# A change to a kernel

A Trainium2 kernel in raw Bass. Each change is traced through the code before it is run; then its result is given, and at the end why.

## The inputs

From the reference program:

~~~python
D_MODEL = 2048
BATCH = 1
SEQ = 512
DEPTH = 2
GRID_W = 64
CTX_LEN = 256
HEAD_DIM = 128
HALF_DIM = HEAD_DIM // 2
AXIS_FREQS = HEAD_DIM // 4
ROPE_THETA = 10000.0
N_HEADS_A = 8
N_KV_A = 2
N_HEADS_B = 8
N_KV_B = 2
G_A = N_HEADS_A // N_KV_A
G_B = N_HEADS_B // N_KV_B
Q_BLOCK = 128
WINDOW = 128
BAND = Q_BLOCK + 2 * WINDOW
ATTN_SCALE = HEAD_DIM ** -0.5
NEG_INF = -1e30
Q_W = (N_HEADS_A + N_HEADS_B) * HEAD_DIM
KV_A_W = N_KV_A * HEAD_DIM
KV_B_W = N_KV_B * HEAD_DIM
KV_W = 2 * KV_A_W + 2 * KV_B_W
ATTN_WIDTH = Q_W
EVEN_IN = Q_W + KV_W + ATTN_WIDTH
POOL_WIDTH = D_MODEL
POOL_SIZES = (2, 4, 8, 16)
N_POOL_GROUPS = len(POOL_SIZES)
POOL_GROUP = POOL_WIDTH // N_POOL_GROUPS
ODD_IN = 2 * POOL_WIDTH
EPS = 1e-6
N_EVEN = (DEPTH + 1) // 2
N_ODD = DEPTH // 2
DEPTH_2 = 1
SB_HEADS = D_MODEL // (2 * HEAD_DIM)
RET_HEADS = D_MODEL // (2 * HEAD_DIM)
SB_WIDTH = SB_HEADS * HEAD_DIM
RET_WIDTH = RET_HEADS * HEAD_DIM
MIX_WIDTH = SB_WIDTH + RET_WIDTH
RET_CHUNK = 128
def setup_inputs(seed=0):
    out = dict(first_inputs(seed))
    for name, value in second_inputs(seed + 1).items():
        if name != "x":
            out[name + "_2"] = value
    return out
def setup_inputs(seed=0):
    import zlib
    import numpy as np
    out = dict(_drawn_inputs(seed))
    spreads = {}
    factors = {'ev_pre_g': 2.772,
     'ev_post_g': 3.002,
     'ev_q_norm': 8.0,
     'ev_k_norm': 8.0,
     'ev_sink': 8.0,
     'od_post_g': 3.659,
     'norm_gain_2': 4.48,
     'sb_q_gain_2': 8.0,
     'sb_k_gain_2': 8.0,
     'ret_norm_gain_2': 8.0}
    for name, (base, spread) in spreads.items():
        noise = np.random.default_rng([zlib.crc32(name.encode()), seed]).standard_normal(out[name].shape)
        drawn = base * np.exp(spread * noise) if base else spread * noise
        out[name] = __import__('jax').numpy.asarray(drawn.astype(out[name].dtype))
    for name, factor in factors.items():
        out[name] = (out[name] * factor).astype(out[name].dtype)
    return out
~~~

## The kernel

This version passes the check below. Parts that the changes do not touch are left out, as marked.

~~~python
from contextlib import ExitStack
import concourse.bass as bass
from concourse import mybir
F32 = mybir.dt.float32
F32R = mybir.dt.float32r
ALU = mybir.AluOpType
ACT = mybir.ActivationFunctionType
AX_X = mybir.AxisListType.X
P = 128
D = 2048
KT = 16
SEQ = 512
# ... lines 13 to 31 left out
    def up(self, *keys, by=1):
        self.n += by
        for k in keys:
            self.value[k] = self.n
        return self.sem, by
class Count:
    def then_inc(self, sem, by):
        return self
# ... lines 40 to 46 left out
    def wait_ge(self, sig, key):
        if self.real:
            v = sig.value[key]
            if v > self.past.get(sig.sem.name, 0):
                self.o.wait_ge(sig.sem, v)
                self.past[sig.sem.name] = v
# ... lines 53 to 55 left out
def build(nc, ctx, T, out):
# ... lines 57 to 61 left out
    def place(name, shape, dt, at=None):
# ... lines 63 to 65 left out
        if at is None:
            at = top[0]
# ... lines 68 to 71 left out
    HLO, _ = place("HLO", [P, KT, SEQ], F32R)
    Y, y0 = place("Y", [P, KT, SEQ], F32)
    CT, _ = place("CT", [P, KT, CTX], F32, y0)
    CLO, _ = place("CLO", [P, KT, CTX], F32R, y0)
    CHI, _ = place("CHI", [P, KT, CTX], F32R, y0 + 4 * KT * CTX)
    XN = [place(f"XN{i}", [P, D], F32, h0 + 4 * i * D)[0] for i in range(6)]
    LATE = [place(f"LATE{i}", [P, 4, 256], F32, h0 + 4 * SEQ * (KT + 8 + 2 * i))[0] for i in range(4)]
    NR, NS = 3, 3
    RAW = [place(f"RAW{i}", [P, 4, 256], F32)[0] for i in range(NR)]
    WHI = [place(f"WHI{i}", [P, 4, 256], F32R)[0] for i in range(NS)]
    WLO = [place(f"WLO{i}", [P, 4, 256], F32R)[0] for i in range(NS)]
    MRAW, MWIDE = [], []
    for i in range(2):
        tile, at = place(f"MRAW{i}", [P, 4, 256], F32)
        MRAW.append(tile)
        MWIDE.append(place(f"MWIDE{i}", [P, 2, 512], F32, at)[0])
    MACC, _ = place("MACC", [P, 512], F32)
    d0 = top[0]
    SQ2 = [place(f"SQ{i}", [P, SEQ], F32)[0] for i in range(2)]
    TM, _ = place("TM", [P, SEQ], F32)
    TY, _ = place("TY", [P, SEQ], F32)
    TT_, _ = place("TT", [P, SEQ], F32)
    DUMP, _ = place("DUMP", [P, D], F32, d0)
    RB, _ = place("RB", [P, 6, P], F32, d0 - 2048)
    IDN, _ = place("IDN", [P, P], F32)
    ONE, _ = place("ONE", [P, P], F32)
    CS, _ = place("CS", [P, SEQ], F32)
    SN, _ = place("SN", [P, SEQ], F32)
    MK, _ = place("MK", [P, 3, P], F32)
    COL, _ = place("COL", [P, 304], F32)
    MOD, _ = place("MOD", [P, 3, 48], F32)
    MODX, _ = place("MODX", [P, 32], F32)
    SC, _ = place("SC", [P, 48], F32)
    SM, _ = place("SM", [P, 64], F32)
# ... lines 106 to 125 left out
    YSQ = [scratch(f"YSQ{i}", [P, SEQ], F32, 32 * K1 + i * 2 * K1) for i in range(2)]
    XY = [scratch(f"XY{i}", [P, SEQ], F32, 36 * K1 + i * 2 * K1) for i in range(2)]
    SUMS = [scratch(f"SUM{i}", [P, SEQ], F32, 40 * K1 + i * 2 * K1) for i in range(3)]
    XR = scratch("XR", [P, KT, SEQ], F32, 0)
# ... lines 130 to 147 left out
    SQ4 = SQ2 + [TM, TT_]
# ... lines 149 to 152 left out
    def bank(name, n=512):
        return ctx.enter_context(nc.psum_tensor(name, [P, n], F32))
    G = [[bank("G0"), bank("G1")], [bank("G2"), bank("G3")]]
    S = bank("S", 1024)
    TB = bank("TB")
# ... lines 158 to 164 left out
    back = [sig(f"back{i}") for i in range(4)]
# ... lines 166 to 171 left out
    p_col, p_xt, p_stat, p_row, p_cols, p_gemm, p_red, p_score, p_turn, p_pv = on_chip(
        "p_col", "p_xt", "p_stat", "p_row", "p_cols", "p_gemm", "p_red", "p_score", "p_turn", "p_pv")
    p_z, p_cum, p_sv, p_out = on_chip("p_z", "p_cum", "p_sv", "p_out")
    a_intro, a_whi, a_xt, a_sq, a_rs, a_row, a_h, a_ev, a_exp, a_turn, a_silu, a_sqy = on_chip(
        "a_intro", "a_whi", "a_xt", "a_sq", "a_rs", "a_row", "a_h", "a_ev", "a_exp", "a_turn", "a_silu", "a_sqy")
    a_ph, a_st, a_out, a_sum = on_chip("a_ph", "a_st", "a_out", "a_sum")
    v_intro, v_wlo, v_xt, v_rs, v_xn, v_cols, v_h, v_acc, v_msum, v_mod, v_nr, v_sm, v_gate, v_silu = on_chip(
        "v_intro", "v_wlo", "v_xt", "v_rs", "v_xn", "v_cols", "v_h", "v_acc", "v_msum", "v_mod", "v_nr", "v_sm", "v_gate",
        "v_silu")
    v_ysp, v_ux, v_tile, v_pool, v_res, v_st, v_out, v_xy = on_chip(
        "v_ysp", "v_ux", "v_tile", "v_pool", "v_res", "v_st", "v_out", "v_xy")
    g_sum, g_ux, g_pad, g_pool = on_chip("g_sum", "g_ux", "g_pad", "g_pool")
    XS = nc.dram_tensor("x_spill", [P, KT, SEQ], F32)
    MUL, ADD, SUB, MAX, MIN = ALU.mult, ALU.add, ALU.subtract, ALU.max, ALU.min
# ... lines 186 to 221 left out
    chunks = [c for u in units for c in u]
# ... lines 223 to 233 left out
    for i, slot in enumerate(job_slot):
        job_before.append(last_in.get(slot))
        last_in[slot] = i
    mod_jobs = ([(T["ev_mod_w"][0], nb, 0, 0, 160) for nb in range(8, 12)]
# ... lines 238 to 247 stand in the diff
        return h // 4 if h < 8 else 2 + (h - 8) // 4
    def score_jobs(h, qt):
        if not banded(h):
            return 0, [(j, j * P) for j in range(6)]
        t0, t1 = max(0, qt - 1), min(3, qt + 1)
        n = t1 - t0 + 1
        lo = 512 - n * P
        return lo, [(t0 + j, lo + j * P) for j in range(n)] + [(4, 512), (5, 640)]
    def pooled_in(g):
        return 2 if g % 2 == 0 else 1
    def make_plan():
# ... lines 259 to 261 left out
        at = {"load": 0, "split": 0, "use": 0, "unit": 0, "pair": 0, "heads": False}
# ... lines 263 to 265 left out
        def put(*stage):
            todo.append(stage)
        def load_next():
            if at["load"] < len(chunks):
                put("load", at["load"])
                at["load"] += 1
        def split_next():
            put("split", at["split"])
            at["split"] += 1
            load_next()
# ... lines 276 to 287 left out
        def unit(work, quiet=False):
# ... lines 289 to 292 left out
            for c in range(n):
                i = at["use"]
                at["use"] += 1
                while at["split"] <= i:
                    split_next()
                work(u, i, c, c == n - 1)
                if not at["heads"]:
                    reduce_pending()
                while at["split"] < min(i + NS, len(chunks)):
                    split_next()
# ... lines 303 to 305 left out
        def gemm(kind, layer, quiet=False):
            pair = at["pair"] % 2
            gated(pair)
            def work(u, i, c, last):
                for nt in range(2):
                    for jj in range(2):
                        put("mm", kind, layer, u, i, c, nt, jj, pair, last)
                        step(background)
            return unit(work, quiet), pair
        def gemm_dual(layer, tiles):
            first = at["pair"] % 2
            gated(0)
            gated(1)
# ... lines 319 to 334 stand in the diff
            return u, first
        def gemm_two(layer, tail):
            first = at["pair"] % 2
            gated(first)
            def work(u, i, c, last):
                uu, k0 = TWO[c]
                pair = (first + uu) % 2
# ... lines 342 to 345 left out
                for nt in range(2):
                    for jj in range(2):
                        put("mm2", "y", layer, u, i, uu, k0, nt, jj, pair)
                        step(background)
            return unit(work), first
        def gemm_tok(layer, tiles, pair):
            def work(u, i, c, last):
                for t in range(tiles):
                    put("mt", layer, u, i, c, t, pair, last, t == tiles - 1)
# ... lines 355 to 385 left out
        def prologue():
# ... lines 387 to 393 left out
            ready, near = [], []
# ... lines 395 to 451 left out
        for nt in range(2):
# ... lines 453 to 458 left out
        u, pair = gemm("hc", 1)
        finish(task)
        for nt in range(2):
# ... lines 462 to 464 left out
        pair = at["pair"] % 2
# ... lines 466 to 550 left out
        def project_out(layer, h_unit):
# ... lines 552 to 559 left out
            u, first = gemm_two(layer, tail)
            for uu in range(2):
                for nt in range(2):
                    put("o_copy", layer, 2 * uu + nt, (first + uu) % 2, nt, u, (u, "two", uu, nt))
            more = products(layer, range(4), 3)
            for uu in range(2, 8):
                if layer == 3:
                    if uu % 2 == 0:
                        background.append(write_out(uu // 2 - 1))
                else:
                    background.append(more)
                u, pair = gemm("y", layer, uu == 7 and layer < 3)
                if layer == 1 and uu < 6:
                    step([mods])
                finish(more)
# ... lines 575 to 581 stand in the diff
            for k in tiles:
                for _ in range(apart):
                    yield
                put("o_more", layer, k)
                if k == 13:
                    for _ in range(7):
                        yield
# ... lines 589 to 598 stand in the diff
                        put("x_keep", layer, k // 4)
                    put("tile", layer, k, h_unit)
                    if k > 2:
                        yield
                        yield
            return gemm_dual(layer, tiles())
# ... lines 605 to 608 left out
        at["heads"] = False
# ... lines 610 to 640 left out
        for g in range(4):
            if g == 0:
                u, first = first_unit
# ... lines 644 to 731 left out
        for n in range(8):
            for x, what in enumerate("qk"):
                if n == 0:
                    u, first = first_unit
# ... lines 736 to 791 left out
    def level_of(g, level):
        lo, hi, cur, sh = 1, 544, 1, 1
        for _ in range(level):
            lo, hi, cur, sh = lo + sh, hi - sh, 3 - cur, 2 * sh
# ... lines 796 to 825 left out
    def pool_program(e):
        def add(o, a, b):
            return e.o.tensor_tensor(o, a, b, ADD)
        def scratch_free(layer):
            if layer == 1:
                e.wait_ge(p_pv, 15)
            elif layer == 2:
                e.wait_ge(p_gemm, ("mix", 3))
                e.wait_ge(v_pool, (3, "lo", 3))
# ... lines 835 to 841 left out
        for stage, *a in plan:
            if stage == "x_spill":
# ... lines 844 to 848 left out
                e.o.dma_start(XS.ap()[:, 4 * q:4 * q + 4, :], XR[:, 4 * q:4 * q + 4, :]).then_inc(
                    *spill.up((1, q), *([1] if q == 3 else []), by=16))
            elif stage == "x_back":
# ... lines 852 to 854 left out
                e.o.dma_start(XR[:, 4 * q:4 * q + 4, :], XS.ap()[:, 4 * q:4 * q + 4, :]).then_inc(
                    *back[q].up(layer, by=16))
            elif stage == "o_copy":
                layer, k, pair, nt, u, done = a
                if layer < 3 and 0 < k < 14:
                    e.wait_ge(a_sqy, (layer, k))
                    if k > 1:
                        e.wait_ge(g_sum, (layer, k - 1))
# ... lines 863 to 884 stand in the diff
                g, = a
                e.wait_ge(g_ux, (1, 15))
                if g:
                    e.wait_ge(v_pool, (g - 1, "rc"))
                e.o.dma_start(RC[:, :], T["t_rcnt"][g]).then_inc(*rcd.up(g, by=16))
            elif stage == "pool_level":
                g, level = a
                cur, nxt, lo, hi, sh = level_of(g, level)
                if level:
                    e.wait_ge(g_pool, (g, level - 1))
                else:
                    e.wait_ge(v_pool, (g, "pairs"))
# ... lines 897 to 903 stand in the diff
            elif stage == "decay":
                h, = a
                if h == 8:
                    e.wait_ge(p_sv, (7, "end"))
# ... lines 908 to 920 left out
        for i in range(len(chunks) - NR, len(chunks)):
# ... lines 922 to 925 left out
    def act_program(e):
# ... lines 927 to 930 left out
        def af(o, i, fn, bias=0.0, scale=1.0):
            return e.o.activation(o, i, fn, bias=bias, scale=scale)
# ... lines 933 to 960 left out
        for stage, *a in plan:
# ... lines 962 to 1062 left out
            elif stage == "softmax":
                h, qt, n = a
                lo, jobs = score_jobs(h, qt)
# ... lines 1066 to 1089 left out
            elif stage == "silu_a":
# ... lines 1091 to 1095 left out
                af(t, G[pair][nt][:, :], ACT.Abs).then_inc(*a_silu.up((layer, k, 1)))
                e.wait_ge(a_silu, (layer, k, 1))
                af(t, t, ACT.Exp, 0.0, -1.0).then_inc(*a_silu.up((layer, k, 2)))
                e.wait_ge(a_silu, (layer, k, 2))
                af(t, t, ACT.Ln, 1.0).then_inc(*a_silu.up((layer, k, 3)))
                sq[0] = v_silu, (layer, k)
            elif stage == "silu_b":
                layer, k, pair, nt, u = a
                e.wait_ge(v_silu, (layer, k, "log"))
                af(SQ2[0][:, :], SQ2[0][:, :], ACT.Exp).then_inc(*a_silu.up((layer, k, 4)))
            elif stage == "y_split":
                layer, k, hu = a
                e.wait_ge(v_gate, (layer, k))
                e.wait_ge(p_gemm, first_chunk[hu] + k // 4)
                cp(HHI[:, k, :], Y[:, k, :]).then_inc(*a_h.up(("y", layer, k)))
            elif stage == "o_copy":
                layer, k, pair, nt, u, done = a
                if layer < 3:
                    e.wait_ge(p_gemm, done)
# ... lines 1115 to 1123 left out
                        e.wait_ge(v_ysp, (layer, 15))
                    t = SQ4[k % 4] if k else SUMS[0]
                    af(t[:, :], G[pair][nt][:, :], ACT.Square).then_inc(*a_sqy.up((layer, k)))
                    if k and k % 4 < 2:
# ... lines 1128 to 1137 stand in the diff
                else:
                    scratch_free(layer)
                t = YSQ[k % 2] if k else SUMS[2]
                af(t[:, :], Y[:, k, :], ACT.Square).then_inc(*a_sq.up(("e", layer, k)))
            elif stage == "o_rstd":
                layer, = a
                e.wait_ge(v_rs, (("o", layer), 1))
                af(COL[:, 4:8], COL[:, 0:4], ACT.Ln).then_inc(*a_rs.up((("o", layer), 1)))
                e.wait_ge(a_rs, (("o", layer), 1))
                af(COL[:, 4:8], COL[:, 4:8], ACT.Exp, 0.0, -0.5).then_inc(*a_rs.up((("o", layer), 2)))
            elif stage == "n_rstd":
                layer, = a
                e.wait_ge(v_rs, (("n", layer), "sum"))
                af(COL[:, 24:28], NORM2, ACT.Ln, SM[:, 50:51], 1.0 / D).then_inc(*a_rs.up((("n", layer), 1)))
                e.wait_ge(a_rs, (("n", layer), 1))
                af(COL[:, 24:28], COL[:, 24:28], ACT.Exp, 0.0, -0.5).then_inc(*a_rs.up((("n", layer), 2)))
            elif stage == "tile":
                layer, k, hu = a
                e.wait_ge(p_gemm, (hu, 1))
                for j in (k, k + 1):
                    e.wait_ge(v_tile, (layer, j, "scaled"))
                    e.o.activation(HHI[:, j, :], SQ2[j % 2][:, :], ACT.Identity,
                                   bias=MOD[:, layer - 1, j:j + 1]).then_inc(*a_h.up(("t", layer, j)))
                    sq[j % 2] = v_tile, (layer, j)
            elif stage == "u_copy":
                g, j, pair, nt, done = a
                e.wait_ge(p_gemm, done)
                e.wait_ge(g_pad, 2)
                if g:
                    e.wait_ge(v_pool, (g - 1, "lo", 3))
                cp(UP[0][:, j, 16:528], G[pair][nt][:, :]).then_inc(*a_ev.up(("u", g, j)))
            elif stage == "pool_split":
                g, j = a
                e.wait_ge(v_pool, (g, "mean"))
                if g:
                    e.wait_ge(p_gemm, ("mix", g - 1))
                cp(PHI[:, j, :], UP[pooled_in(g)][:, j, 16:528]).then_inc(*a_ph.up((g, j)))
# ... lines 1175 to 1181 stand in the diff
                e.wait_ge(p_gemm, done)
                if n >= 2:
                    e.wait_ge(p_sv, (2 * n - 3, "end"))
                cp((Q2 if what == "q" else K2)[n % 2][:, nt, :], G[pair][nt][:, :]).then_inc(
                    *a_ev.up((what + "3", 2 * n + nt)))
            elif stage == "v3_copy":
                n, i, pair, u = a
                e.wait_ge(p_gemm, (u, 1))
                if n >= 2:
                    e.wait_ge(p_sv, (2 * n - 3, "end"))
                cp(V2[n % 2][:, 2 * i:2 * i + 2, :], G[pair][i][:, :].rearrange("p (t n) -> p t n", t=2)).then_inc(
                    *a_ev.up(("v3", n, i)))
# ... lines 1194 to 1196 left out
            elif stage == "st_z":
# ... lines 1198 to 1203 left out
                af(ta, z, ACT.Abs).then_inc(*a_st.up((h, kt, 1)))
                e.wait_ge(a_st, (h, kt, 1))
                af(ta, ta, ACT.Exp, 0.0, -1.0).then_inc(*a_st.up((h, kt, 2)))
                e.wait_ge(a_st, (h, kt, 2))
                af(ta, ta, ACT.Ln, 1.0).then_inc(*a_st.up((h, kt, 3)))
# ... lines 1209 to 1211 left out
                cp(SPH[:, OFF[kt]:OFF[kt] + n], TA[1][:, c0:SEQ]).then_inc(*a_st.up((h, kt, "hi")))
# ... lines 1213 to 1249 left out
    def dve_program(e):
        sq = [None, None]
        turned = None
        def tt(o, a, b, op):
            return e.o.tensor_tensor(o, a, b, op)
        def ts(o, a, s1, s2, op0, op1=None):
            return e.o.tensor_scalar(o, a, s1, s2, op0, op1) if op1 else e.o.tensor_scalar(o, a, s1, None, op0)
        def stt(o, a, s, b, op0, op1):
            return e.o.scalar_tensor_tensor(out=o, in0=a, scalar=s, in1=b, op0=op0, op1=op1)
# ... lines 1259 to 1282 left out
        for stage, *a in plan:
# ... lines 1284 to 1385 left out
            elif stage == "nr_apply":
                key, = a
                what, h = key
                t, n, gain = rows_of(key)
# ... lines 1390 to 1431 left out
            elif stage == "score":
                h, qt = a
                lo, jobs = score_jobs(h, qt)
# ... lines 1435 to 1441 left out
            elif stage == "softmax":
                h, qt, n = a
                lo, jobs = score_jobs(h, qt)
# ... lines 1445 to 1470 left out
            elif stage == "silu_a":
# ... lines 1472 to 1474 left out
                stt(t, G[pair][nt][:, :], 0.0, t, MIN, SUB).then_inc(*v_silu.up((layer, k, "log")))
                sq[0] = v_silu, (layer, k)
            elif stage == "silu_b":
# ... lines 1478 to 1480 left out
                if layer == 1:
                    e.wait_ge(p_gemm, (2, 1))
# ... lines 1483 to 1485 left out
                if layer == 2:
                    stt(Y[:, k, :], z, COL[:, 128 + k:129 + k], t, MUL, MUL).then_inc(*v_silu.up((layer, k)))
                else:
                    tt(Y[:, k, :], z, t, MUL).then_inc(*v_silu.up((layer, k)))
            elif stage == "gate_gain":
                layer, = a
                e.wait_ge(v_mod, (3, 15)[layer - 1])
                g = MOD[:, layer - 1, 32:48]
                tt(g, g, COL[:, 32 + 32 * layer:48 + 32 * layer], MUL).then_inc(*v_intro.up(("gate", layer)))
            elif stage == "y_split":
                layer, k, hu = a
                e.wait_ge(a_h, ("y", layer, k))
                tt(HLO[:, k, :], Y[:, k, :], f(HHI[:, k, :]), SUB).then_inc(*v_ysp.up((layer, k)))
            elif stage == "o_copy":
                layer, k, pair, nt, u, done = a
                if layer == 3:
                    e.wait_ge(p_gemm, done)
                    e.wait_ge(v_mod, 27)
                    e.wait_ge(v_ysp, (3, 15))
                    e.wait_ge(back[k // 4], 3)
                    stt(Y[:, k, :], G[pair][nt][:, :], MOD[:, 2, 32 + k:33 + k], XR[:, k, :], MUL, ADD).then_inc(
# ... lines 1507 to 1514 stand in the diff
                    e.wait_ge(v_xy, (layer, k - 2, "xy"))
                elif layer == 1:
                    e.wait_ge(p_pv, 15)
                else:
                    e.wait_ge(p_gemm, ("mix", 3))
                    e.wait_ge(v_pool, (3, "lo", 3))
                t = XY[k % 2] if k else SUMS[1]
                tt(t[:, :], Y[:, k, :], XR[:, k, :], MUL).then_inc(*v_xy.up((layer, k)))
                if 0 < k < 14:
                    e.wait_ge(a_sq, ("e", layer, k))
                    if k > 1:
                        e.wait_ge(v_xy, (layer, k - 1, "yy"))
                    tt(SUMS[2][:, :], SUMS[2][:, :], YSQ[k % 2][:, :], ADD).then_inc(*v_xy.up((layer, k, "yy")))
                    e.wait_ge(v_xy, (layer, k))
                    tt(SUMS[1][:, :], SUMS[1][:, :], t[:, :], ADD).then_inc(*v_xy.up((layer, k, "xy")))
# ... lines 1530 to 1535 stand in the diff
                tt(t, y, y, MUL).then_inc(*v_rs.up((("o", layer), 2)))
                e.wait_ge(v_rs, (("o", layer), 2))
                stt(t, t, -0.5, m, MUL, MUL).then_inc(*v_rs.up((("o", layer), 3)))
                e.wait_ge(v_rs, (("o", layer), 3))
                stt(ROOT1, t, 1.5, y, ADD, MUL).then_inc(*v_rs.up((("o", layer), 4)))
            elif stage == "n_rstd":
                layer, = a
                m, y, t = COL[:, 20:24], COL[:, 24:28], COL[:, 28:32]
                e.wait_ge(p_stat, ("m", layer))
                e.wait_ge(v_rs, (("o", layer - 1), 4))
                tt(t, S[:, 520:524], ROOT1, MUL).then_inc(*v_rs.up((("n", layer), "yy")))
                e.wait_ge(v_rs, (("n", layer), "yy"))
                stt(t, S[:, 516:520], 2.0, t, MUL, ADD).then_inc(*v_rs.up((("n", layer), "xy")))
                e.wait_ge(v_rs, (("n", layer), "xy"))
                tt(t, t, ROOT1, MUL).then_inc(*v_rs.up((("n", layer), "added")))
                e.wait_ge(v_rs, (("n", layer), "added"))
                tt(NORM2, NORM2, t, ADD).then_inc(*v_rs.up((("n", layer), "total")))
# ... lines 1553 to 1555 left out
                ts(m, NORM2, 1.0 / D, EPS, MUL, ADD).then_inc(*v_rs.up((("n", layer), 1)))
                e.wait_ge(a_rs, (("n", layer), 2))
                tt(t, y, y, MUL).then_inc(*v_rs.up((("n", layer), 2)))
                e.wait_ge(v_rs, (("n", layer), 2))
# ... lines 1560 to 1586 stand in the diff
                    e.wait_ge(a_h, ("t", layer, j))
                    stt(HLO[:, j, :], SQ2[j % 2][:, :], MOD[:, layer - 1, j:j + 1], f(HHI[:, j, :]), ADD,
                        SUB).then_inc(*v_tile.up((layer, j)))
                    sq[j % 2] = v_tile, (layer, j)
            elif stage == "pool_first":
                g, = a
                e.wait_ge(a_ev, ("u", g, 3))
                if g:
                    e.wait_ge(v_pool, (g - 1, "lo", 3))
                tt(UP[1][:, :, 1:544], UP[0][:, :, 0:543], UP[0][:, :, 1:544], ADD).then_inc(
# ... lines 1597 to 1687 left out
            elif stage == "rt_mean":
                h, = a
                e.wait_ge(p_stat, ("m", h))
                stt(LS[:, :], TB[:, :], -1.0 / 128, LS[:, :], MUL, ADD).then_inc(*v_st.up((h, "centred")))
                sq[1] = p_stat, ("r", h)
            elif stage == "rt_norm":
                h, = a
                rstd(("r", h), SEQ, TB[:, :], 128)
                e.wait_ge(v_rs, (("r", h), 4))
                stt(LS[:, :], LS[:, :], COL[:, 136 + h:137 + h], TY[:, :], MUL, MUL).then_inc(
# ... lines 1698 to 1700 left out
                tt(Y[:, h, :], LS[:, :], Y[:, h, :], MUL).then_inc(*v_gate.up((3, h)))
# ... lines 1702 to 1710 left out
    def pe_program(e):
        tb, ob = (v_intro, "sink"), None
# ... lines 1713 to 1716 left out
        def tr(o, i):
            return e.o.transpose(o, i, IDN[:, :])
        def token_sums(x, tile, start):
            for n in range(4):
# ... lines 1721 to 1728 stand in the diff
        e.wait_ge(par, "par")
        e.wait_ge(sel, "sink")
        for i in range(3):
            tr(TB[:, i * P:(i + 1) * P], PR[:, i, :])
        mm(TB[:, 384:392], ONE[0:1, :], SM[0:1, 0:8], True, True).then_inc(*p_col.up(1))
        for stage, *a in plan:
            if stage == "x_turn":
                n, q = a
                bank = (TB, OB, G[1][0], G[1][1])[q]
                e.wait_ge(xnd[n], n)
                free = (tb, ob, gf[1][0], gf[1][1])[q]
# ... lines 1740 to 1744 left out
                if q == 0:
                    tb = v_xt, (n, q)
# ... lines 1747 to 1750 left out
            elif stage == "x_cast":
                e.wait_ge(v_xn, 5)
                e.wait_ge(*tb)
# ... lines 1754 to 1759 left out
                tb, ob = (v_xt, "cast"), (a_xt, "cast")
# ... lines 1761 to 1771 left out
            elif stage == "row_cols":
# ... lines 1773 to 1778 left out
                tb = v_cols, (n, "sums")
            elif stage == "kv":
                k, what, part = a
                i = k // 4 * 2 + (0 if what == "k" else 1)
                wh, wl, j = WHI[i % NS], WLO[i % NS], k % 4
                hi, lo = HHI[:, k, :], HLO[:, k, :]
# ... lines 1785 to 1789 left out
                if what == "k":
                    cols = slice(part * P, part * P + P)
# ... lines 1792 to 1796 left out
                else:
# ... lines 1798 to 1800 left out
                    for x in range(2):
                        o = bank[:, x * 256:x * 256 + 256]
                        cols = slice(part % 2 * 256 + x * P, part % 2 * 256 + x * P + P)
# ... lines 1804 to 1808 left out
                if last and j == 3:
                    t.then_inc(*p_gemm.up(i, *([(0, 1 if what == "k" else "v")] if end else [])))
            elif stage == "mm":
                kind, layer, u, i, c, nt, jj, pair, last = a
                wh, wl = WHI[i % NS], WLO[i % NS]
                cols = slice(nt * P, nt * P + P)
                e.wait_ge(v_wlo, i)
                for j in (2 * jj, 2 * jj + 1):
                    k = 4 * c + j
                    hi, lo, (ready, key) = operand(kind, layer, k)
                    e.wait_ge(ready, key)
                    if k == 0:
                        e.wait_ge(*gf[pair][nt])
                    t = split_mm(G[pair][nt][:, :], wh[:, j, cols], wl[:, j, cols], hi, lo, k == 0, last and j == 3)
                    if kind == "hc":
# ... lines 1824 to 1826 left out
                        t = split_mm(OB[:, nt * CTX:(nt + 1) * CTX], wh[:, j, cols], wl[:, j, cols], CHI[:, k, :],
                                     CLO[:, k, :], k == 0 and nt == 0, last and j == 3)
                    if j == 3 and (nt or last):
                        named = ([i] if nt else []) + ([(u, nt)] if last else [])
                        if kind == "p" and nt and u == mix_last[layer]:
                            named.append(("mix", layer))
                        t.then_inc(*p_gemm.up(*named))
            elif stage == "mm2":
                kind, layer, u, i, uu, k0, nt, jj, pair = a
                wh, wl = WHI[i % NS], WLO[i % NS]
                cols = slice(nt * P, nt * P + P)
                e.wait_ge(v_wlo, i)
# ... lines 1839 to 1848 stand in the diff
            elif stage == "mt":
                layer, u, i, c, t_, pair, last, final = a
                wh, wl = WHI[i % NS], WLO[i % NS]
                bank = (G[pair] + [OB])[t_ // 2]
                o = bank[:, t_ % 2 * 256:t_ % 2 * 256 + 256]
                e.wait_ge(v_wlo, i)
                for j in range(4):
                    k = 4 * c + j
                    if t_ < 4:
                        cols = slice(t_ * P, t_ * P + P)
                        hi, lo = HHI[:, k, cols], HLO[:, k, cols]
                        ready, key = operand("h", layer, k)[2]
                    else:
                        cols = slice((t_ - 4) * P, (t_ - 4) * P + P)
                        hi, lo = CHI[:, k, cols], CLO[:, k, cols]
                        ready, key = v_h, ("c", k)
                    e.wait_ge(ready, key)
# ... lines 1866 to 1868 left out
                    mm(o, hi, wh[:, j, :], begin, False)
                    mm(o, lo, wh[:, j, :], False, False)
                    t = mm(o, hi, wl[:, j, :], False, last and j == 3)
                if final:
                    t.then_inc(*p_gemm.up(i, *([(u, 1)] if last else [])))
# ... lines 1874 to 1885 left out
            elif stage == "mod_sum":
# ... lines 1887 to 1892 left out
                tb = v_msum, t
            elif stage == "nr_stat":
# ... lines 1895 to 1899 left out
                tb = v_rs, (key, 1)
# ... lines 1901 to 1903 left out
            elif stage == "q_stat":
# ... lines 1905 to 1911 left out
                tb = v_rs, (("q", p), 1)
            elif stage == "score":
                h, qt = a
                lo, jobs = score_jobs(h, qt)
# ... lines 1916 to 1925 left out
            elif stage == "turn":
                h, qt, n, part, final = a
                bank = OB if part else TB
                jobs = score_jobs(h, qt)[1][4 * part:4 * part + 4]
                e.wait_ge(v_sm, (h, qt, "p"))
                e.wait_ge(*(ob if part else tb))
# ... lines 1932 to 1936 left out
                else:
                    tb = a_turn, (h, qt, part)
            elif stage == "pv":
                h, = a
                col = slice(kv_of(h) * P, kv_of(h) * P + P)
                e.wait_ge(a_ev, ("v", 1, 2))
                e.wait_ge(*tb)
# ... lines 1944 to 1948 left out
            elif stage == "gate":
                ob = v_gate, (1, a[0])
            elif stage == "silu_b":
                layer, k, pair, nt, u = a
                gf[pair][nt] = v_silu, (layer, k)
# ... lines 1954 to 1962 stand in the diff
                e.wait_ge(*sf[1])
                for x, (done, key) in enumerate(((g_sum, (layer, 13)), (v_xy, (layer, 13, "xy")),
# ... lines 1965 to 1977 stand in the diff
                e.wait_ge(*tb)
# ... lines 1979 to 1985 stand in the diff
                e.wait_ge(v_rs, (("n", layer), 4))
                e.wait_ge(*sf[0])
                for n in range(4):
                    t = tr(S[:, n * P:(n + 1) * P], ROOT2[:, n:n + 1].to_broadcast([P, P]))
                t.then_inc(*p_xt.up(("r2", layer)))
                sf = [(v_tile, (layer, 15, "scaled")), (v_rs, (("n", layer), "xy"))]
            elif stage == "u_copy":
                g, j, pair, nt, done = a
                gf[pair][nt] = a_ev, ("u", g, j)
# ... lines 1995 to 1997 left out
            elif stage == "qk_copy":
                what, n, nt, pair, done = a
                gf[pair][nt] = a_ev, (what + "3", 2 * n + nt)
            elif stage == "v3_copy":
                n, i, pair, u = a
                gf[pair][i] = a_ev, ("v3", n, i)
# ... lines 2004 to 2010 left out
            elif stage == "st_w":
# ... lines 2012 to 2014 left out
                e.wait_ge(v_st, (h, kt, "lo"))
                e.wait_ge(*tb)
# ... lines 2017 to 2023 left out
                tb = v_st, (h, kt, "sum")
            elif stage in ("st_v", "rt_v"):
# ... lines 2026 to 2028 left out
                first, final = (3, 0) if stick else (0, 3)
# ... lines 2030 to 2039 left out
            elif stage == "rt_mean":
# ... lines 2041 to 2044 left out
                tb = v_st, (h, "centred")
            elif stage == "rt_norm":
# ... lines 2047 to 2050 left out
                tb = v_rs, (("r", h), 1)
            elif stage == "x_out":
# ... lines 2053 to 2061 left out
                else:
                    tb = a_out, (q, i)
# ... lines 2064 to 2084 left out
def tables():
# ... lines 2086 to 2089 left out
    low = np.where(i[None, :] >= i[:, None], 0.0, -1e30)
# ... lines 2091 to 2131 left out
~~~

## The check

Each version is built for the chip and then run in the instruction-level simulator with its race detector on. The run must end, and the outputs must be finite and agree with the reference within bounds. A version can fail by a data race, a semaphore race, a deadlock, NaN or inf, wrong values, a read of memory that it has not written, or a refusal by the build. The simulator fills memory that was never written with NaN and refuses most reads of bytes that still belong to an earlier tile. The race detector takes semaphore waits and drains, with what follows from them, as order. Queue order serves between TensorE's matmuls and transposes, except in the row-tile case below; on another engine it does not order a compute instruction's write after an earlier compute instruction's read, whatever the distance. It also counts as data races, when nothing orders them, two engines on one PSUM bank and 32-partition quadrant, reads included; two matmuls from different row tiles of one tiling mode into one bank and quadrant; and two Pool instructions in which different Q7 cores both read or both write the same 16 partitions, the cores being counted from each operand's start partition. A wait on an engine's compute instruction covers its earlier compute instructions. Most reads of SBUF or PSUM bytes last written under another tensor's name are refused, padding included.

## Change 1, to the kernel above

~~~diff
--- before.py
+++ after.py
@@ -238,10 +238,6 @@
                 + [(T["od_mod_w"][0], nb, 1, 0, 208) for nb in range(12)]
                 + [(T["w_ada_2"][0], nb, 2, 32, 256) for nb in range(12)])
     TWO = [(0, 0), (0, 4), (0, 8), (1, 0), (1, 4), (1, 8), (0, 12), (1, 12)]
-    def added_by_pool(k):
-        return k > 3
-    def x_done(layer, k):
-        return (g_ux, (layer, k)) if added_by_pool(k) else (v_ux, (layer, k, 2))
     def banded(h):
         return h >= 8
     def kv_of(h):
@@ -319,16 +315,19 @@
             u = at["unit"]
             at["unit"] += 1
             at["pair"] += 2
-            for c in range(8):
-                i = at["use"]
-                at["use"] += 1
+            i0 = at["use"]
+            at["use"] += 8
+            while at["split"] <= i0 + 1:
+                split_next()
+            halves = [(0, 0), (1, 0), (0, 1), (1, 1)] + [(c, jj) for c in range(2, 8) for jj in range(2)]
+            for c, jj in halves:
+                i = i0 + c
                 while at["split"] <= i:
                     split_next()
-                for jj in range(2):
-                    for nt in range(2):
-                        put("mm2", "h", layer, u, i, c % 2, c // 2 * 4, nt, jj, (first + c) % 2)
-                    next(tiles, None)
-                while at["split"] < min(i + NS, len(chunks)):
+                for nt in range(2):
+                    put("mm2", "h", layer, u, i, c % 2, c // 2 * 4, nt, jj, (first + c) % 2)
+                next(tiles, None)
+                while jj and at["split"] < min(i + NS, len(chunks)):
                     split_next()
             for _ in tiles:
                 pass
@@ -575,7 +574,10 @@
                 for nt in range(2):
                     put("o_copy", layer, 2 * uu + nt, pair, nt, u, (u, nt))
                     if layer < 3 and uu == 7:
-                        put("o_more", layer, 14 + nt)
+                        put("o_more" if nt == 0 else "o_last", layer, 14 + nt, pair, nt, (u, nt))
+                if layer < 3 and uu == 7:
+                    for x, k in ((0, 14), (0, 15), (1, 14), (2, 14)):
+                        put("o_tail", layer, x, k)
                 more = products(layer, (2 * uu, 2 * uu + 1), 3)
             return u
         def products(layer, tiles, apart):
@@ -589,10 +591,14 @@
                     put("o_sums", layer)
         def next_layer(layer, h_unit):
             put("o_rstd", layer - 1)
+            put("o_tail", layer - 1, 1, 15)
+            put("o_tail", layer - 1, 2, 15)
+            for j in range(3):
+                put("x_add", layer - 1, j)
             put("n_rstd", layer)
             def tiles():
                 for k in range(0, KT, 2):
-                    for j in ((0, 1), (2, 3, 4, 5))[k // 2] if k < 4 else (k + 2, k + 3):
+                    for j in ((), (3, 4, 5))[k // 2] if k < 4 else (k + 2, k + 3):
                         if j < KT:
                             put("x_add", layer - 1, j)
                     if k % 4 == 2:
@@ -863,22 +869,17 @@
                     add(SUMS[0][:, :], SUMS[0][:, :], SQ4[k % 4][:, :]).then_inc(*g_sum.up((layer, k)))
             elif stage == "x_add":
                 layer, k = a
-                if added_by_pool(k):
-                    e.wait_ge(v_ux, (layer, k, 1))
-                    e.wait_ge(back[k // 4], layer)
-                    add(Y[:, k, :], Y[:, k, :], XR[:, k, :]).then_inc(*g_ux.up((layer, k)))
+                e.wait_ge(v_ux, (layer, k))
+                e.wait_ge(back[k // 4], layer)
+                add(Y[:, k, :], Y[:, k, :], XR[:, k, :]).then_inc(*g_ux.up((layer, k)))
             elif stage == "x_keep":
                 layer, q = a
-                if q:
-                    e.wait_ge(g_ux, (layer - 1, 4 * q + 3))
-                else:
-                    e.wait_ge(v_ux, (layer - 1, 3, 2))
+                e.wait_ge(g_ux, (layer - 1, 4 * q + 3))
                 e.wait_ge(back[q], layer - 1)
                 e.o.dma_start(XS.ap()[:, 4 * q:4 * q + 4, :], Y[:, 4 * q:4 * q + 4, :]).then_inc(
                     *spill.up((layer, q), *([layer] if q == 3 else []), by=16))
             elif stage == "pads":
                 e.wait_ge(g_ux, (1, 15))
-                e.wait_ge(v_ux, (1, 3, 2))
                 for i in range(3):
                     e.o.memset(UP[i][:, :, :], 0.0).then_inc(*g_pad.up(i))
             elif stage == "pool_first":
@@ -897,7 +898,7 @@
                 add(UP[nxt][:, :, lo:hi], UP[cur][:, :, lo - sh:hi - sh], UP[cur][:, :, lo + sh:hi + sh]).then_inc(
                     *g_pool.up((g, level)))
             elif stage == "tables3":
-                e.wait_ge(*x_done(2, 0))
+                e.wait_ge(g_ux, (2, 0))
                 e.o.dma_start(CS[:, :], T["t_rope_b"][0]).then_inc(*rope.up("cs3", by=16))
                 e.o.dma_start(SN[:, :], T["t_rope_b"][1]).then_inc(*rope.up("b", by=16))
                 e.o.dma_start(MK[:, :, :], T["t_sb"].rearrange("a p n -> p a n")).then_inc(*tri.up("sb", by=16))
@@ -1128,10 +1129,14 @@
                         sq[k % 4] = g_sum, (layer, k)
                     e.wait_ge(v_ysp, (layer, 15))
                     e.wait_ge(v_intro, ("gate", layer))
+                    if k == 15:
+                        e.wait_ge(v_xy, (layer, 13, "yy"))
+                        af(YSQ[1][:, :], G[pair][nt][:, :], ACT.Square, 0.0, MOD[:, layer - 1, 47:48]).then_inc(
+                            *a_sq.up(("e", layer, k)))
                     cp(Y[:, k, :], G[pair][nt][:, :], MOD[:, layer - 1, 32 + k:33 + k]).then_inc(
                         *a_ev.up(("o", layer, k)))
             elif stage == "o_more":
-                layer, k = a
+                layer, k = a[:2]
                 e.wait_ge(a_ev, ("o", layer, k))
                 if k > 2:
                     e.wait_ge(v_xy, (layer, k - 2, "yy"))
@@ -1175,7 +1180,7 @@
             elif stage == "tables3":
                 e.wait_ge(tri, "sb")
                 cp(TRIR[:, :], MK[:, 0, :]).then_inc(*a_intro.up("tri"))
-                e.wait_ge(*x_done(2, 15))
+                e.wait_ge(g_ux, (2, 15))
                 cp(ONER[:, :], ONE[:, :]).then_inc(*a_intro.up("one"))
             elif stage == "qk_copy":
                 what, n, nt, pair, done = a
@@ -1507,8 +1512,16 @@
                         *v_res.up(k))
                 elif k and k % 4 < 2:
                     sq[k % 4] = g_sum, (layer, k)
+            elif stage == "o_last":
+                layer, k, pair, nt, done = a
+                e.wait_ge(p_gemm, done)
+                e.wait_ge(v_intro, ("gate", layer))
+                e.wait_ge(back[k // 4], layer)
+                e.wait_ge(v_xy, (layer, k - 2, "xy"))
+                stt(XY[k % 2][:, :], G[pair][nt][:, :], MOD[:, layer - 1, 32 + k:33 + k], XR[:, k, :], MUL, MUL).then_inc(
+                    *v_xy.up((layer, k)))
             elif stage == "o_more":
-                layer, k = a
+                layer, k = a[:2]
                 e.wait_ge(a_ev, ("o", layer, k))
                 e.wait_ge(back[k // 4], layer)
                 if k > 2:
@@ -1530,6 +1543,10 @@
             elif stage == "o_rstd":
                 layer, = a
                 m, y, t = COL[:, 0:4], COL[:, 4:8], COL[:, 8:12]
+                e.wait_ge(v_mod, (11, 23)[layer - 1])
+                g = MOD[:, layer, 16:32]
+                gain = COL[:, 80:96] if layer == 1 else COL[:, 112:128]
+                stt(g, g, 1.0, gain, ADD, MUL).then_inc(*v_intro.up(("gain", layer + 1)))
                 e.wait_ge(p_stat, ("o", layer, 15))
                 ts(m, OB[:, 0:4], 1.0 / D, EPS, MUL, ADD).then_inc(*v_rs.up((("o", layer), 1)))
                 e.wait_ge(a_rs, (("o", layer), 2))
@@ -1560,27 +1577,20 @@
                 stt(t, t, -0.5, m, MUL, MUL).then_inc(*v_rs.up((("n", layer), 3)))
                 e.wait_ge(v_rs, (("n", layer), 3))
                 stt(ROOT2, t, 1.5, y, ADD, MUL).then_inc(*v_rs.up((("n", layer), 4)))
-                e.wait_ge(v_mod, (11, 23)[layer - 2])
-                g = MOD[:, layer - 1, 16:32]
-                gain = COL[:, 80:96] if layer == 2 else COL[:, 112:128]
-                stt(g, g, 1.0, gain, ADD, MUL).then_inc(*v_intro.up(("gain", layer)))
             elif stage == "x_add":
                 layer, k = a
                 e.wait_ge(p_xt, ("r1", layer))
+                e.wait_ge(a_ev, ("o", layer, k))
                 e.wait_ge(a_sq, ("e", layer, k))
                 e.wait_ge(v_xy, (layer, k))
-                tt(Y[:, k, :], TB[:, :], Y[:, k, :], MUL).then_inc(*v_ux.up((layer, k, 1)))
-                if not added_by_pool(k):
-                    e.wait_ge(v_ux, (layer, k, 1))
-                    e.wait_ge(back[k // 4], layer)
-                    tt(Y[:, k, :], Y[:, k, :], XR[:, k, :], ADD).then_inc(*v_ux.up((layer, k, 2)))
+                tt(Y[:, k, :], TB[:, :], Y[:, k, :], MUL).then_inc(*v_ux.up((layer, k)))
             elif stage == "tile":
                 layer, k, hu = a
                 e.wait_ge(p_xt, ("r2", layer))
                 e.wait_ge(v_intro, ("gain", layer))
                 for j in (k, k + 1):
                     e.wait_ge(*sq[j % 2])
-                    e.wait_ge(*x_done(layer - 1, j))
+                    e.wait_ge(g_ux, (layer - 1, j))
                     stt(SQ2[j % 2][:, :], Y[:, j, :], MOD[:, layer - 1, 16 + j:17 + j], S[:, 0:512], MUL,
                         MUL).then_inc(*v_tile.up((layer, j, "scaled")))
                 for j in (k, k + 1):
@@ -1721,8 +1731,10 @@
                 o = OB[:, n:n + 1] if x == 0 else S[:, 512 + 4 * x + n:513 + 4 * x + n]
                 t = mm(o, tile[:, n * P:(n + 1) * P], ONE[:, 0:1], start and n == 0, True)
             return t
-        def split_mm(o, wh, wl, hi, lo, start, stop):
+        def split_mm(o, wh, wl, hi, lo, start, stop, low=None):
             mm(o, wh, hi, start, False)
+            if low:
+                e.wait_ge(*low)
             mm(o, wh, lo, False, False)
             return mm(o, wl, hi, False, stop)
         e.wait_ge(cst, "cst")
@@ -1839,10 +1851,13 @@
                 for j in (2 * jj, 2 * jj + 1):
                     k = k0 + j
                     hi, lo, (ready, key) = operand(kind, layer, k)
-                    e.wait_ge(ready, key)
+                    if kind == "h":
+                        e.wait_ge(a_h, ("t", layer, k))
+                    else:
+                        e.wait_ge(ready, key)
                     if k == 0:
                         e.wait_ge(*gf[pair][nt])
-                    t = split_mm(G[pair][nt][:, :], wh[:, j, cols], wl[:, j, cols], hi, lo, k == 0, k == 15)
+                    t = split_mm(G[pair][nt][:, :], wh[:, j, cols], wl[:, j, cols], hi, lo, k == 0, k == 15, (ready, key))
                     if k == 15 or nt and j == 3:
                         t.then_inc(*p_gemm.up(*([i] if nt and j == 3 else []),
                                               *([(u, "two", uu, nt)] if k == 15 else [])))
@@ -1954,9 +1969,6 @@
             elif stage == "o_copy":
                 layer, k, pair, nt, u, done = a
                 gf[pair][nt] = (a_ev, ("o", layer, k)) if layer < 3 else (v_res, k)
-                if layer < 3 and k >= 14:
-                    e.wait_ge(a_sqy, (layer, k))
-                    token_sums(0, SQ4[k % 4], False).then_inc(*p_stat.up(("o", layer, k)))
             elif stage == "o_sums":
                 layer, = a
                 e.wait_ge(*ob)
@@ -1965,13 +1977,13 @@
                                                  (v_xy, (layer, 13, "yy")))):
                     e.wait_ge(done, key)
                     token_sums(x, SUMS[x], x < 2)
-            elif stage == "o_more":
-                layer, k = a
-                if k >= 14:
-                    e.wait_ge(v_xy, (layer, k))
-                    token_sums(1, XY[k % 2], False)
-                    e.wait_ge(a_sq, ("e", layer, k))
-                    token_sums(2, YSQ[k % 2], False).then_inc(*p_stat.up(*([("m", layer + 1)] if k == 15 else [])))
+            elif stage == "o_tail":
+                layer, x, k = a
+                done, key = ((a_sqy, (layer, k)), (v_xy, (layer, k)), (a_sq, ("e", layer, k)))[x]
+                e.wait_ge(done, key)
+                t = token_sums(x, (SQ4[k % 4], XY[k % 2], YSQ[k % 2])[x], False)
+                if k == 15 and x != 1:
+                    t.then_inc(*p_stat.up(("o", layer, k) if x == 0 else ("m", layer + 1)))
             elif stage == "o_rstd":
                 layer, = a
                 e.wait_ge(v_rs, (("o", layer), 4))
@@ -1979,7 +1991,7 @@
                 for n in range(4):
                     t = tr(TB[:, n * P:(n + 1) * P], ROOT1[:, n:n + 1].to_broadcast([P, P]))
                 t.then_inc(*p_xt.up(("r1", layer)))
-                tb = v_ux, (layer, 15, 1)
+                tb = v_ux, (layer, 15)
                 ob = v_rs, (("o", layer), 4)
             elif stage == "n_rstd":
                 layer, = a
~~~

### Trace

1. The diff, hunk by hunk.
- `added_by_pool` and `x_done` go; all Y+XR adds move to Pool (`g_ux`).
- `gemm_dual` splits two chunks first and walks `halves`; touches WHI/WLO slots and banks G0 to G3.
- `project_out` puts `o_last` for k=15 and four `o_tail` stages; touches OB and S columns.
- `next_layer` puts the last two tails and `x_add` 0 to 2 before `n_rstd`; `tiles()` uses `((), (3, 4, 5))`.
- Pool: `x_add` waits on `v_ux` and `back` for every k and raises `g_ux`; `x_keep`, `pads` and `tables3` wait on `g_ux` for the adds.
- ACT: `o_copy` at k=15 also writes YSQ[1] from G; `o_more` takes `a[:2]`; `tables3` waits `g_ux`.
- DVE: new `o_last` reads G, MOD, XR and writes XY[1]; the gain product moves from `n_rstd` to `o_rstd`; `x_add` gains an `a_ev` wait and loses its second add; `tile` waits `g_ux`.
- PE: `split_mm` gets `low`; `mm2` waits `a_h` then the operand's key; statistics move to `o_tail`; `tb` key is renamed.

2. `gemm_dual` order. `halves` has 4 + 12 = 16 entries, and the old loop called `next(tiles)` 8×2 = 16 times. The first trips are (0,0), (1,0), (0,1), (1,1). Chunk 0 and chunk 1 both have k0 = 0, so both need k = 0,1 first, then k = 2,3. A middle trip is c=4, jj=0 with k0=8 and k=8,9; the last is c=7, jj=1 with k=14,15. The first loop splits through i0+1, inside NS=3 slots. `p_gemm` is raised for chunk i only at jj=1, nt=1, so chunk 0 still comes before chunk 1. A later split follows a `jj` of 1 and needs chunk i+NS-3 finished, which has been issued. The four accumulation groups sit in four separate banks, so the `start` of one clears no bits of another. This order holds.

3. Does `tile` 0 have its inputs? `x_add` 0, 1, 2 are put before `n_rstd`; at k=0 no add is put; at k=2 adds 3, 4, 5; at k=4 adds 6, 7; at k=12 adds 14, 15; at k=14 the filter stops 16 and 17. `tile` 2 needs adds 2 and 3, both earlier in the plan. Each key is written before its use.

4. HLO under the later wait. `mm2` waits `a_h, ("t", layer, k)` before the HHI product, and `split_mm` then does `if low: e.wait_ge(*low)` before the `lo` product. The tuple `(ready, key)` is passed for both kinds. For kind "y" the same wait has already been made. The body of `operand` is left out, so its key cannot be read, but it is the same key that guarded both reads before.

5. Moved adds. DVE writes Y[k] with `v_ux.up((layer, k))`; Pool waits `v_ux, (layer, k)` and `back[k // 4]`, then adds in place. DVE `tile` waits `g_ux`. `x_keep` of quarter 0 waits `g_ux, (layer-1, 3)`; Pool's increments are in k order, so that covers 0 to 3. `pads` waits `g_ux` 15, which covers all sixteen. Pool operands are SBUF only. The write of Y[15] by DVE follows the ACT copy through the new `e.wait_ge(a_ev, ("o", layer, k))`; XY[15] no longer depends on Y, so the `v_xy` wait alone does not show that copy done.

6. Gain moved to `o_rstd`. With layer=1 it waits v_mod 11, takes `MOD[:, 1, 16:32]` and COL 80:96, and raises `("gain", 2)`. With layer=2 the values are 23, `MOD[:, 2, ...]`, COL 112:128. These equal the removed lines after the shift by one. The modulation jobs' stages are left out, but `o_rstd` and `n_rstd` were adjacent in the old plan, so no job came between them.

7. Statistics. x=0 goes to OB for k=14, 15, with `p_stat ("o", layer, 15)` on the last. x=1 and x=2 go to S columns 516 and 520. Tails (1,15) and (2,15) follow `o_rstd`; the last raises `("m", layer + 1)`, matching the key DVE `n_rstd` waits for with its own layer. Their starts are False after `o_sums` opened the columns. All x and k parts are present: 14 and 15 once each for three sums.

8. YSQ[1] and XY[1] reuse. ACT waits `v_xy, (layer, 13, "yy")`, the last reader of YSQ[1]. DVE `o_last` waits `(layer, 13, "xy")`, the last reader of XY[1]. Operands of `o_last` are one PSUM tensor, a [P,1] scalar and one SBUF tensor, which VectorE can take.

9. Who touches G[pair][1] at k=15? The plan order is `o_copy` 14, `o_more` 14, `o_copy` 15, `o_last` 15, with nt=1 for k=15. ACT in `o_copy` reads that bank three times: `af(t[:, :], G[pair][nt][:, :], ACT.Square)`, then the new `af(YSQ[1][:, :], G[pair][nt][:, :], ...)`, then `cp(Y[:, k, :], G[pair][nt][:, :], ...)`. DVE in `o_last` reads the same [P,512] fp32 tile, one whole 2 KiB bank over all four quadrants: `stt(XY[k % 2][:, :], G[pair][nt][:, :], ...)`.

10. Is there an order between the two engines? DVE's waits in `o_last` are `p_gemm done`, `v_intro gate`, `back[3]` and `v_xy (layer, 13, "xy")`. None is an ACT increment of `o_copy` 15. The latest ACT signal DVE has taken is `a_ev ("o", layer, 14)` from `o_more` 14, which precedes all three reads. In the other direction, ACT waits for `v_xy (13, "yy")`, `v_ysp 15` and the gate; all precede `o_last`. Lines 1115 to 1123 are left out of ACT's branch, but they are unchanged, and in the old plan `v_xy (layer, 15)` came only after `a_ev ("o", layer, 15)`, so a wait for it there would have been a cycle. `back` comes from Pool DMAs already issued for quarter 3; even if those wait on something earlier of ACT, they cannot depend on `o_copy` 15, since `o_more` already used `back[3]` for k=12 and 13.

11. Both engines are released by the same `p_gemm (u, 1)`, so the reads can really overlap. The Trainium skill, on PSUM collisions, states that ScalarE and VectorE reads of one bank and quadrant collide, reads included, and the check counts the pair as a race. The old code had DVE read Y from SBUF after `a_ev`, so this pairing is new. It occurs for layer 1 and again for layer 2.

12. Is the bank rewritten too early as well? `gf[pair][1]` names only `a_ev ("o", layer, 15)`. PE runs `o_tail` (1,15), which waits `v_xy, (layer, 15)`, before `gemm_dual` starts, so the later write is ordered after the DVE read. That part closes.

13. Weighing. The loop reorder, Pool adds, gain and statistics trace through consistently. The ACT and DVE reads of G[pair][1] at k=15 have no order on any schedule, and layer 1 meets them first. No cycle was found that would stop the run earlier. The forecast is a data race in the form of a PSUM bank conflict.

Verdict before the run: it fails with a data race (chance of passing: 5 in 100).

### Result

The version failed with a data race.

~~~text
PsumBankConflict: PSUM bank conflict (core 0): DVE READ(G3) and the earlier Activation READ(G3) both use PSUM bank 3, partitions 0-31, and nothing orders them: the earlier instruction is Activation instruction #590 and engine DVE is only synchronized with Activation instructions through #588.
Prior Instruction I-3075 : ACT Activation wait:S[s_g_sum]>=11 out=[dt.float32@TT_83_set:[[512, 128], [1, 512]]] in=[dt.float32@G3_set:[[512, 128], [1, 512]], 0, 1, 0] func=ActivationFunctionType.Square  update:S[s_a_sqy]++1
Current Instruction I-7292 : DVE TensorScalarPtr wait:S[s_v_xy]>=40 out=[dt.float32@XY1_113_set:[[512, 128], [1, 512]]] in=[dt.float32@G3_set:[[512, 128], [1, 512]], dt.float32@MOD_92_set+47:[[144, 128], [1, 1]], dt.float32@XR_117_set+7680:[[8192, 128], [1, 512]]] op0=AluOpType.mult reverse0=False op1=AluOpType.mult reverse1=False apply_transpose=False is_tensor_scalar_addr=False is_scalar_tensor_tensor=True is_tensor_tensor_scan=False negate_second_output=False  update:S[s_v_xy]++1
  Fil
~~~

## Trying a fix

Steps 9 to 11 found this: bank 3 is `G3`, Activation #590 is the first of three `o_copy` 15 reads, and DVE's `o_last` is ordered only through #588. DVE must wait for the last read, `a_ev` 15. The message's tail is cut.

~~~diff
--- before.py
+++ after.py
@@ -1519,4 +1519,5 @@
                 e.wait_ge(back[k // 4], layer)
                 e.wait_ge(v_xy, (layer, k - 2, "xy"))
+                e.wait_ge(a_ev, ("o", layer, k))
                 stt(XY[k % 2][:, :], G[pair][nt][:, :], MOD[:, layer - 1, 32 + k:33 + k], XR[:, k, :], MUL, MUL).then_inc(
                     *v_xy.up((layer, k)))
~~~

The `a_ev` key is raised by the last of ACT's three reads, so all precede DVE's read in both layers. ACT's printed waits need nothing from `o_last`, so no cycle appears. PE still takes `v_xy` 15 before reusing the bank. The remaining risk is a later race in the moved adds, the early `tables3` loads or the HLO wait, which the first fault hid and which left-out lines could decide. Chance of passing: 82 in 100.

The patched version passed the check.

The run confirms that one wait orders the pair in both layers and that no further fault shows under the check; the patched version was not run on a chip, and no hunk was tested alone. The patch cures the fault but gives up the overlap of DVE's product with ACT's three reads. "DVE must wait for the last read" is too strong: ACT's three reads could instead wait for DVE's product. Taking `Y` would not avoid the wait, since the copy that writes `Y[15]` is the instruction that raises `a_ev` 15. No other printed place needs mending.

## Why change 1 failed

The rule is that of the PSUM page of the Trainium skill: ScalarE and VectorE on one bank and quadrant at the same time raise `PSUM_COLLISION` even when both only read, and colliding readers mostly get wrong data. Before the change, `o_more` made DVE wait for `a_ev` and take `Y`, so only ACT read the bank. One matmul's signal releases both reads, so a chip would likely be harmed (not run).

The trace in hindsight. The forecast was right. Steps 9 and 10 decided it.

Step 5 misnames a buffer in "XY[15] no longer depends on Y": only XY[0] and XY[1] exist, and the product of k=15 goes to XY[1]. That this product does not depend on Y holds for the failing version, where it is taken from G and not from Y. In the patched version `o_last` itself waits for the ACT copy, so the `a_ev` wait in `x_add` is covered a second time at k=15.

Step 2 is off by one in "needs chunk i+NS-3 finished": after chunk i the loop splits up to chunk i+2, and with NS = 3 that chunk reuses the slot of chunk i-1, which is i+NS-4. Chunk i-1 has been issued by then, so the step's conclusion stands.

Step 4 rested on the left-out body of `operand`, and step 6 on left-out modulation stages. The patched version keeps the whole change, the loop reorder, `low`, the Pool adds, the moved gain and `o_tail` included, so its pass clears those doubts under the check. Step 10's guess about lines 1115 to 1123 is settled by the message: nothing there ordered the pair. The trace named no second fault, and none showed.

To carry over. When a change makes another engine read or write a PSUM bank, list every engine's access to that bank and find what orders each pair of accesses that two different engines make to one 32-partition quadrant of it, reads against reads included.
